# A change to a kernel

A Trainium2 kernel in raw Bass. Each change is traced through the code before it is run; then its result is given, and at the end why.

## The inputs

From the reference program:

~~~python
D_MODEL = 2048
BATCH = 1
SEQ = 512
DEPTH = 1
DEC_BATCH = 8
DEC_SEQ = 8
PAST_LEN = 2048
PAGE_SIZE = 128
A_WINDOWS = (128, 512, 2048)
A_DILATIONS = (1, 4, 16)
A_GROUPS = 3
A_HEADS = 8
A_HEAD_DIM = 128
A_WIDTH = A_HEADS * A_HEAD_DIM
A_QBLOCK = 128
ATT_SCALE = A_HEAD_DIM ** -0.5
SSM_D_INNER = D_MODEL
SSM_HEAD_DIM = 64
SSM_HEADS = SSM_D_INNER // SSM_HEAD_DIM
SSM_GROUPS = 8
SSM_D_STATE = 128
SSM_CONV_W = 4
SSM_CHUNK = 128
SSM_CONV_DIM = SSM_D_INNER + 2 * SSM_GROUPS * SSM_D_STATE
QKV_WIDTH = A_GROUPS * A_WIDTH
IN_SPLITS = (QKV_WIDTH, QKV_WIDTH, QKV_WIDTH, A_WIDTH, SSM_D_INNER, SSM_CONV_DIM, SSM_HEADS, D_MODEL, D_MODEL)
IN_WIDTH = sum(IN_SPLITS)
NORM_EPS = 1e-6
kernel_name = "hybrid_dilated_attn_ssd_step"
_drawn_inputs = setup_inputs
def setup_inputs(seed: int = 0) -> dict:
    key = jax.random.key(seed)
    ks = jax.random.split(key, 24)
    f32 = jnp.float32
    def nrm(k, shape, s):
        return jax.random.normal(k, shape, f32) * s
    wb = [min(w, PAST_LEN) for w in A_WINDOWS]
    kv_shape = lambda n: (DEPTH, DEC_BATCH, n, 2, A_HEADS, A_HEAD_DIM)
    dt0 = jnp.exp(jax.random.uniform(ks[15], (DEPTH, SSM_HEADS), f32, np.log(1e-3), np.log(1e-1)))
    return {
        "x_prompt": nrm(ks[0], (BATCH, SEQ, D_MODEL), 1.0),
        "x_sample": nrm(ks[1], (DEC_BATCH, DEC_SEQ, D_MODEL), 1.0),
        "cache_a_w128": nrm(ks[2], kv_shape(wb[0]), 1.0),
        "cache_a_w512": nrm(ks[3], kv_shape(wb[1]), 1.0),
        "cache_a_w2048": nrm(ks[4], kv_shape(wb[2]), 1.0),
        "state_conv": nrm(ks[5], (DEPTH, DEC_BATCH, SSM_CONV_W - 1, SSM_CONV_DIM), 1.0),
        "state_ssm": nrm(ks[6], (DEPTH, DEC_BATCH, SSM_HEADS, SSM_HEAD_DIM, SSM_D_STATE), 0.1),
        "c_prompt": nrm(ks[7], (BATCH, D_MODEL), 1.0),
        "c_sample": nrm(ks[8], (DEC_BATCH, D_MODEL), 1.0),
        "w_ada": nrm(ks[9], (DEPTH, D_MODEL, 3 * D_MODEL), 0.2 * D_MODEL ** -0.5),
        "b_ada": nrm(ks[10], (DEPTH, 3 * D_MODEL), 0.01),
        "g_pre": 1.0 + nrm(ks[11], (DEPTH, D_MODEL), 0.05),
        "g_post": 1.0 + nrm(ks[12], (DEPTH, D_MODEL), 0.05),
        "w_in": nrm(ks[13], (DEPTH, D_MODEL, IN_WIDTH), D_MODEL ** -0.5),
        "conv_w": nrm(ks[14], (DEPTH, SSM_CONV_W, SSM_CONV_DIM), SSM_CONV_W ** -0.5),
        "conv_b": nrm(ks[16], (DEPTH, SSM_CONV_DIM), 0.01),
        "dt_bias": dt0 + jnp.log(-jnp.expm1(-dt0)),
        "a_log": jnp.log(jax.random.uniform(ks[17], (DEPTH, SSM_HEADS), f32, 1.0, 16.0)),
        "d_skip": 1.0 + nrm(ks[18], (DEPTH, SSM_HEADS), 0.05),
        "g_ssm": 1.0 + nrm(ks[19], (DEPTH, SSM_D_INNER), 0.05),
        "w_o_a": nrm(ks[20], (DEPTH, A_WIDTH, D_MODEL), A_WIDTH ** -0.5),
        "w_o_b": nrm(ks[21], (DEPTH, SSM_D_INNER, D_MODEL), SSM_D_INNER ** -0.5),
        "w_o": nrm(ks[22], (DEPTH, D_MODEL, D_MODEL), D_MODEL ** -0.5),
    }
def setup_inputs(seed=0):
    import zlib
    import numpy as np
    out = dict(_drawn_inputs(seed))
    spreads = {}
    factors = {'g_post': 8.0, 'conv_b': 3.402, 'd_skip': 8.0, 'g_ssm': 8.0, 'w_o_a': 4.46}
    for name, (base, spread) in spreads.items():
        noise = np.random.default_rng([zlib.crc32(name.encode()), seed]).standard_normal(out[name].shape)
        drawn = base * np.exp(spread * noise) if base else spread * noise
        out[name] = __import__('jax').numpy.asarray(drawn.astype(out[name].dtype))
    for name, factor in factors.items():
        out[name] = (out[name] * factor).astype(out[name].dtype)
    return out
~~~

## The kernel

This version passes the check below. Parts that the changes do not touch are left out, as marked.

~~~python
from contextlib import ExitStack
import concourse.bass as bass
from concourse import mybir
F32 = mybir.dt.float32
F32R = mybir.dt.float32r
ACT = mybir.ActivationFunctionType
ALU = mybir.AluOpType
AX = mybir.AxisListType.X
ds = bass.ds
P = 128
D = 2048
KT = D // P
SEQ = 512
NB = 8
NT = 8
SAMP = NB * NT
TOK = SEQ + SAMP
NSEQ = 1 + NB
GROUPS = ((128, 1), (512, 4), (2048, 16))
H = 8
E = 128
AW = H * E
# ... lines 23 to 26 left out
CONV = D + 2 * 8 * 128
COL_DT = COL_XBC + CONV
SH = 32
COL_R = COL_DT + SH
INW = COL_R + 2 * D
CW = 4
SG = 8
HALF = TOK // 2
# ... lines 35 to 40 left out
def shape_constants():
# ... lines 42 to 45 left out
    lag = 4 * i[:, None] + 3 - np.arange(MASK0)[None, :]
# ... lines 47 to 52 left out
    for g, (_, d) in enumerate(GROUPS):
        for q in range(NT):
            dec[0, q, g, 0:8] = np.where(np.arange(8) >= q // d, 0, neg)
            for half in range(2):
                lag = q - (4 * half + np.arange(4))
# ... lines 58 to 67 left out
class Mem:
    def __init__(self, nc, ctx):
        self.nc, self.ctx = nc, ctx
        self.sems = []
# ... lines 72 to 75 left out
    def sem(self, name):
# ... lines 77 to 79 left out
        self.sems.append(self.nc.alloc_semaphore(name=name))
# ... lines 81 to 87 left out
BLOCK0 = HEADS0 + 7 * H + 31
UNITS = ([("q", g, h) for g in (2, 1, 0) for h in range(H)]
# ... lines 90 to 92 left out
for _g in range(SG):
    UNITS += [("x", _g, j) for j in range(4)]
    UNITS += [("s", _g - 1, j) for j in range(2)] if _g else [("r", 0, 30), ("r", 0, 31)]
UNITS += [("s", SG - 1, j) for j in range(2)]
NU1 = len(UNITS)
A0, B0, O0 = NU1, NU1 + KT, NU1 + 2 * KT
UNITS += [(kind, 0, n) for kind in "ABO" for n in range(KT)]
NU = len(UNITS)
KINDS = [kind for kind, _, _ in UNITS]
UNIT = {unit: u for u, unit in enumerate(UNITS)}
NADA = 2 * KT
NGATE = KT
KA = AW // P
STREAM = []
for _u in range(NU):
    STREAM.append(("u", _u))
# ... lines 109 to 114 stand in the diff
    kind, g, n = UNITS[u]
    if kind in "qkv":
        return "qkv".index(kind) * QKV + g * AW + n * E, P
# ... lines 118 to 123 left out
    if kind == "t":
        return COL_DT, SH
    if kind == "r":
        return COL_R + n * P, P
# ... lines 128 to 154 left out
SPLIT_OA, SPLIT_Y, SPLIT_M = KT, KT + KA, 2 * KT + KA
# ... lines 156 to 164 left out
def phase_all(nc, A, S):
    with ExitStack() as ctx:
# ... lines 167 to 169 left out
        raw = m.sb("w_raw", [P, 3, KT, P])
        wh = m.sb("w_hi", [P, 2, KT, P], F32R)
        wl = m.sb("w_lo", [P, 2, KT, P], F32R)
# ... lines 173 to 176 left out
        side = m.sb("side", [P, 18432])
        acc = [m.ps(f"acc{i}", (P, 2, 512)) for i in range(2)]
        ps_t, ps_w, ps_s = m.ps("ps_t"), m.ps("ps_w"), m.ps("ps_s", (P, 1024))
# ... lines 180 to 209 left out
        c32 = side[:, 14944:15456].rearrange("p (k s) -> p k s", s=32)
# ... lines 211 to 238 left out
        Bm = side[0:SAMP, 1920:2944].rearrange("p (b n) -> p b n", b=NB)
        dec2 = side[:, 2944:3968].rearrange("p (a h n) -> p a h n", a=2, h=4)
        El2 = side[:, 3968:4992].rearrange("p (a h n) -> p a h n", a=2, h=4)
        Cs = side[:, 4992:5504].rearrange("p (h n) -> p h n", h=4)
        Sout = side[:, 4992:5248].rearrange("p (j n) -> p j n", j=2)
# ... lines 244 to 251 stand in the diff
        ysq = side[:, 8928:10080].rearrange("p (j t) -> p j t", j=2)
        selr = side[0:27, 8928:9440]
        rst = side[:, 8928:9504]
        yT = side[:, 10080:11232].rearrange("p (j t) -> p j t", j=2)
        xa2 = side[:, 11232:15840].rearrange("p (a q t) -> p a q t", a=2, q=4)
        dr, dn, dtv, seg = (side[0:SH, 13536 + TOK * i:13536 + TOK * (i + 1)] for i in range(4))
        dt_raw = side[0:SH, 10208:10208 + TOK]
        zs = side[:, 15840:16992].rearrange("p (j t) -> p j t", j=2)
        csv = side[0:SH, 15840:15840 + TOK]
        sel = side[:, 16992:17100].rearrange("p (q r) -> p q r", q=4)
        extS = side[:, 17100:17276].rearrange("p (a b t) -> p a b t", a=2, b=NB)
        stc = side[:, 17276:17372].rearrange("p (q b k) -> p q b k", q=4, b=NB)
# ... lines 264 to 267 left out
        dsk = side[:, 17764:17780]
        hv = side[0:SH, 17780:17784]
# ... lines 270 to 275 stand in the diff
        xT = ([raw[:, i, :, :].rearrange("p k n -> p (k n)") for i in range(3)]
              + [side[:, 16384:18432], gpost])
# ... lines 278 to 281 left out
        def sems(*names):
            return [m.sem(n) for n in names]
        c_in, v_in, x_in, const_in = sems("c_in", "v_in", "x_in", "const_in")
        w_in, ra_in = sems("w_in0", "w_in1", "w_in2"), sems("ra_in0", "ra_in1", "ra_in2")
        c_act, c_t, v_t, set_up, pool_set = sems("c_act", "c_t", "v_t", "set_up", "pool_set")
        part_c, part_t = sems("part_c", "part_t")
        ada_used, sq_done, root_done, rstd_done, x_scaled = sems("ada_used", "sq_done", "root_done", "rstd_done", "x_scaled")
        mod_done, h_t, h_m, h_f, a_in, a_hi, a_lo = *sems("mod_done", "h_t", "h_m", "h_f"), sems("a_in0", "a_in1", "a_in2", "a_in3"), *sems("a_hi", "a_lo")
        gate_d, gate_out = sems("gate_d", "gate_out")
        hi, lo, used, evac = sems("hi_done", "lo_done", "mm_done", "evac_done")
        stored = sems("stored0", "stored1")
        tok_t, tok_c, tok_out = sems("tok_t", "tok_c", "tok_out")
        smp_t, smp_c, smp_out = sems("smp_t", "smp_c", "smp_out")
        q_in, d_in, n_in, nq_in = sems("q_in0", "q_in1"), sems("d_in0", "d_in1"), *sems("n_in", "nq_in")
        d_mul, d_sum, n_mul, n_sum = sems("d_mul", "d_sum", "n_mul", "n_sum")
        sm_m, sm_x, sm_e, sm_w = sems("sm_m", "sm_x", "sm_e", "sm_w")
        o_add, fold_t, zd_in, os_g, os_out = sems("o_add", "fold_t", "zd_in", "os_g", "os_out")
        qk_in, va_in, za_in, oa_out = sems("qk_in", "va_in", "za_in", "oa_out")
        at_sc, at_m, at_x, at_e, at_i, at_pt, at_pc, at_o, at_on, at_ot, at_g = sems(
            "at_sc", "at_m", "at_x", "at_e", "at_i", "at_pt", "at_pc", "at_o", "at_on", "at_ot", "at_g")
        copied = m.sem("copied")
        dt_d, dt_a, dt_t, dt_c, cs_out = sems("dt_d", "dt_a", "dt_t", "dt_c", "cs_out")
        st_in, ev_s, cv, xa_s = sems("st_in", "ev_s", "cv", "xa_s")
# ... lines 305 to 311 stand in the diff
        o_t, o_c, fin_in, gg_d, f_sum, f_s, f_d, f_out = sems("o_t", "o_c", "fin_in", "gg_d", "f_sum", "f_s", "f_d", "f_out")
        block = ctx.enter_context(nc.Block())
# ... lines 314 to 323 left out
        def after(eng, sem, n):
            if n > 0:
                eng.wait_ge(sem, n)
# ... lines 327 to 334 left out
        def _(sp):
# ... lines 336 to 338 left out
            for n in range(3):
                sp.dma_start(raw[:, n, :, :].rearrange("p k n -> p (k n)"), A["w_ada_t"][(n % 2) * KT + n // 2]).then_inc(w_in[n], 16)
            r = 0
            for name in ("b_ada", "g_pre", "g_ssm", "conv_b"):
                src = A[name].rearrange("a (r p) -> (a r) p", p=P)
                sp.dma_start(vrows[r:r + src.shape[0], :], src).then_inc(v_in, 16)
                r += src.shape[0]
            sp.dma_start(cwrows, A["conv_w"].rearrange("a k (r p) -> (a k r) p", p=P)).then_inc(v_in, 16)
            for n in range(3, NADA):
                sp.wait_ge(ada_used, n - 2)
# ... lines 349 to 383 stand in the diff
                                 S["rows"][0, :, gi].rearrange("p t e -> p (t e)")).then_inc(q_in[a], 16)
            def key_chunk(j):
# ... lines 386 to 389 left out
            def new_rows(w, a, sem):
                for half in range(2):
                    sp.dma_start(kd[half * 64:half * 64 + 64, a, 0:1536].rearrange("p (g t e) -> p g t e", g=3, e=E),
                                 S["rows"][w, :, :, 4 * half:4 * half + 4, :]).then_inc(sem, 16)
            def new_queries(gi, a):
                for half in range(2):
                    sp.dma_start(qn[half * 64:half * 64 + 64, a, :, :].rearrange("p t e -> p (t e)"),
                                 S["rows"][0, :, gi].rearrange("p t e -> p (t e)")).then_inc(nq_in, 16)
# ... lines 398 to 453 left out
            def attention_loads(half):
                j = half - ATT0
                for h in range(H):
                    if j == 20 * h - 3:
                        last = HEADS0 + 7 * h + 2
# ... lines 459 to 463 left out
                    if j == 20 * h:
# ... lines 465 to 467 left out
                        for gi in range(3):
                            rows = S["kvtok"][:, gi * AW + h * E:gi * AW + (h + 1) * E]
                            order = "(x p) n -> p x n" if gi == 0 else "(p x) n -> p x n"
                            sp.dma_start(vP[:, 4 * gi:4 * gi + 4, :], rows.rearrange(order, x=4)).then_inc(va_in, 16)
                    if j == 20 * h + 4:
                        last = HEADS0 + 7 * h + 6
# ... lines 474 to 477 left out
            def dt_loads(half):
                if half == 2 * BLOCK0 + 2:
# ... lines 480 to 485 left out
                    with nc.allow_non_contiguous_dma(reason="one value a descriptor, once"):
                        for hh in range(2):
                            sp.dma_start(dsk[64 * hh:64 * hh + 64, :], A["d_skip"][0:1, hh:SH:2].to_broadcast((64, KT))).then_inc(const_in, 16)
                if half == 2 * BLOCK0 + 8:
                    sp.wait_ge(dt_d, 5)
                    sp.dma_start(S["csT"], csv).then_inc(cs_out, 16)
            def state_rows(g):
                after(sp, ev_s, 16 * g)
# ... lines 494 to 496 left out
            def log_decays(g, i):
                _, t0, n = SORDER[i]
# ... lines 499 to 515 stand in the diff
                                      (A["s_conv"][0].rearrange("b k c -> (b k) c"), slice(3, 27))):
# ... lines 517 to 537 stand in the diff
                        sp.dma_start(A["p_ssm"][0, 0, 4 * g + 2 * j:4 * g + 2 * j + 2].rearrange("h p n -> (h p) n"), Sout[:, j, :]).then_inc(p_out, 16)
                if o == 21:
                    sp.wait_ge(yn, 2 * g + 2)
                    sp.dma_start(S["ynT"][2 * g * P:(2 * g + 2) * P, :].rearrange("(j p) t -> p j t", p=P), ysq).then_inc(y_out, 16)
            def y_rows(k):
                sp.wait_ge(y_out, 16 * (k // 2 + 1))
                sp.wait_ge(a_in[k % 4], 16 * (k // 4 + 2))
                sp.dma_start(y_raw(k), S["ynT"][k * P:(k + 1) * P, :]).then_inc(a_in[k % 4], 16)
            def out_loads(half):
                if half == 2 * A0 - 4:
                    sp.wait_ge(oa_out, 16 * H)
                    sp.wait_ge(os_out, 16)
                    sp.wait_ge(yd, 10 * (SG - 1))
                    for k in range(4):
                        sp.dma_start(xa2[:, 0, k, :], S["oaT"][k * P:(k + 1) * P, :]).then_inc(a_in[k], 16)
# ... lines 553 to 560 left out
                if half == BASE[SG - 1] + 34:
# ... lines 562 to 565 left out
                    for k in range(KA, KT):
                        y_rows(k)
                for n in range(KT):
                    if half == 2 * (B0 + n) - 1:
                        sp.wait_ge(used, B0)
                        sp.wait_ge(stored[(A0 + n) % 2], 16 * STORES[(A0 + n) % 2][A0 + n])
                        sp.wait_ge(yn, 2 * SG)
                        after(sp, mr_d, 2 * (n - 2) + 1)
                        sp.dma_start(mix[:, n, :], S["maT"][n * P:(n + 1) * P, :]).then_inc(mr_in[n % 2], 16)
                        sp.dma_start(rbs[:, n % KA, :], S["projT"][COL_R + D + n * P:COL_R + D + (n + 1) * P, :]).then_inc(mr_in[n % 2], 16)
                if half == 2 * O0 + 1:
                    sp.wait_ge(a_lo, SPLIT_M + KT)
                    sp.wait_ge(gate_out, 16)
                    sp.dma_start(gpost, A["g_post"][0:1, :].to_broadcast((P, D))).then_inc(fin_in, 16)
                    sp.dma_start(gateP, S["gate"][0:1, :].to_broadcast((P, D))).then_inc(fin_in, 16)
# ... lines 581 to 587 stand in the diff
                if 1 <= u <= NGATE:
                    gate_weights(u - 1)
                if u == 1:
# ... lines 591 to 594 left out
                for half in range(seen(u), seen(u + 1)):
                    if half == 2 * NGATE + 6:
                        sp.wait_ge(gate_d, NGATE)
                        sp.dma_start(S["gate"], grow).then_inc(gate_out, 16)
# ... lines 599 to 601 left out
                    for g in range(SG):
# ... lines 603 to 623 left out
        def _(pool):
            nc.gpsimd.memset(eps, EPS).then_inc(pool_set, 1)
            nc.gpsimd.memset(ones[:, :], 1.0).then_inc(pool_set, 1)
            pieces = [(gi, row, n, b) for b in range(NB) for gi, row, n in
                      [(2, 204 * i, 204) for i in range(10)] + [(1, 168 * i, 168) for i in range(3)] + [(0, 0, 120)]]
            def copy(gi, row, n, b):
                src = cache[gi][b:b + 1, NT + row:NT + row + n, :, :, :].rearrange("b s k h e -> (b s k h e)")
                dst = newbuf[gi][b:b + 1, row:row + n, :, :, :].rearrange("b s k h e -> (b s k h e)")
                pool.dma_start(dst.rearrange("(q x) -> q x", q=16), src.rearrange("(q x) -> q x", q=16)).then_inc(copied, 16)
            def ssm(g, o):
                if o == 4:
                    pool.wait_ge(bt, 5 * g + 1)
                    after(pool, sn_t, 4 * g)
                    if g == 0:
                        pool.wait_ge(const_in, 176)
                    nc.gpsimd.tensor_tensor(Bm, Bt[0:SAMP, 0, :].unsqueeze(1).broadcast_to((SAMP, NB, P)),
                                            owner.unsqueeze(2).broadcast_to((SAMP, NB, P)), ALU.mult).then_inc(bm, 1)
                    pool.wait_ge(bm, g + 1)
# ... lines 642 to 663 stand in the diff
                        sent += 1
# ... lines 665 to 671 stand in the diff
        @block.scalar
        def _(act_e):
            for t in range(4):
# ... lines 675 to 688 left out
            nc.scalar.activation(root[0:SAMP, 4:5], ssq[0:SAMP, 4:5], ACT.Sqrt, bias=eps[0:SAMP, :], scale=1.0 / D).then_inc(root_done, 1)
            for k in range(KT):
                act_e.wait_ge(h_f, k + 1)
# ... lines 692 to 701 stand in the diff
                act_e.wait_ge(tok_t, n + 1)
                if n:
                    act_e.wait_ge(tok_out, HEAD_OUT[u - 1])
                nc.scalar.activation(tokst[:, 0:4, :], ps_t[:, :].rearrange("p (t e) -> p t e", e=E), ACT.Copy).then_inc(tok_c, 1)
                act_e.wait_ge(tok_c, n + 1)
                t0 = 3 if gi == 0 else 0
                act_e.dma_start(outp[gi][:, "qkv".index(kind) - 1, h, :].rearrange("(t p) e -> p t e", p=P), tokst[:, t0:4, :]).then_inc(tok_out, 16)
                if kind == "v":
                    cols = slice(gi * AW + h * E, gi * AW + (h + 1) * E)
                    act_e.dma_start(S["kvtok"][:, cols].rearrange("(t p) e -> p t e", p=P), tokst[:, 0:4, :]).then_inc(tok_out, 16)
            def store_samples(u):
                kind, gi, h = UNITS[u]
                n, w = LAST_ROWS.index(u), "qkv".index(kind)
# ... lines 715 to 854 left out
            def split_oa():
                act_e.wait_ge(used, A0)
                for k in range(KA):
                    act_e.wait_ge(a_in[k % 4], 16 * (k // 4 + 1))
                    src = xa2[:, 0, k, :] if k < 4 else oL[:, k, :].bitcast(F32)
# ... lines 860 to 916 left out
            act_e.wait_ge(tok_out, HEAD_OUT[NU - 1])
            act_e.wait_ge(smp_out, LAST_OUT[NU - 1])
        @block.tensor
        def _(pe):
            ps_h = [a[:, :, :].rearrange("p a n -> p (a n)") for a in acc]
            pe.wait_ge(c_act, 1)
            for k in range(KT):
                mm = nc.tensor.transpose(ps_t[:, k * NSEQ:(k + 1) * NSEQ], cact[:, k * P:(k + 1) * P], ident[0:NSEQ, 0:NSEQ])
            mm.then_inc(c_t, 1)
            pe.wait_ge(v_in, 80)
            nc.tensor.transpose(ps_w[:, 0:112], vrows, ident[0:112, 0:112])
            nc.tensor.transpose(ps_w[:, 128:256], cwrows, ident[:, :]).then_inc(v_t, 1)
            pe.wait_ge(set_up, 2)
# ... lines 930 to 936 stand in the diff
                pe.wait_ge(w_in[n % 3], 16 * (n // 3 + 1))
                if n >= 2:
# ... lines 939 to 947 left out
            def columns(k):
                if k >= 2:
                    pe.wait_ge(h_f, k - 1)
                for t in range(5):
                    n = P if t < 4 else SAMP
                    mm = nc.tensor.transpose(ps_h[k % 2][:, t * P:t * P + n], x[0:n, t, k * P:(k + 1) * P], ident[0:n, 0:n])
                mm.then_inc(h_t, 1)
# ... lines 955 to 962 left out
                    columns(j)
            feature_sums(NADA - 1)
# ... lines 965 to 971 stand in the diff
            def gate_rows(n):
                pe.wait_ge(part_c, NADA + n + 1)
# ... lines 974 to 976 left out
            def multiply(u, half):
                c, cols, kt, kind = u % 2, unit_cols(u)[1], depth(u), KINDS[u]
                if half == 0:
                    pe.wait_ge(lo, u + 1)
                    if u >= 2:
                        free_bank(pe, u - 2)
                out = acc[c][0:cols, half, 0:HALF]
                sl = slice(half * HALF, (half + 1) * HALF)
                first = {A0: SPLIT_OA, B0: SPLIT_Y, O0: SPLIT_M}.get(u) if half == 0 else None
                for k in range(kt):
# ... lines 987 to 991 left out
                    mm = nc.tensor.matmul(out, wl[:, c, k, 0:cols], high, start=False, stop=(k == kt - 1))
                if half == 1:
                    mm.then_inc(used, 1)
            def token_rows(u):
# ... lines 996 to 998 left out
                for t in range(4):
                    mm = nc.tensor.transpose(ps_t[:, t * P:(t + 1) * P], ev[:, u % 2, t * P:(t + 1) * P], ident[:, :])
# ... lines 1001 to 1008 left out
            def attention(half):
# ... lines 1010 to 1013 left out
                if at := step_of(half):
# ... lines 1015 to 1025 left out
                    if step == 2:
                        pe.wait_ge(at_e, n + 1)
                        for y in range(6):
                            mm = nc.tensor.transpose(ps_s[:, y * P:(y + 1) * P], prow[:, y * P:(y + 1) * P], ident[:, :])
                        mm.then_inc(at_pt, 1)
                    if step == 4:
# ... lines 1032 to 1036 left out
                        for y in range(6):
                            vt = y if y < 4 else (4 + r if y == 4 else 8 + r)
                            mm = nc.tensor.matmul(ps_w[:, P:2 * P], pT[:, y, :], vP[:, vt, :], start=(y == 0), stop=(y == 5))
                        mm.then_inc(at_o, 1)
            def fold_halves():
                pe.wait_ge(o_add, 5)
                for t in range(NT):
                    mm = nc.tensor.matmul(ps_t[:, t * SAMP:(t + 1) * SAMP], og[:, 0, t, :], fold[:, :], start=True, stop=True)
                mm.then_inc(fold_t, 1)
            def dt_columns():
                pe.wait_ge(dt_d, 5)
                pe.wait_ge(at_pc, 4 * H)
                for c, t0, n in SORDER:
                    mm = nc.tensor.transpose(Y[0:n, c * SH:(c + 1) * SH], dtv[:, t0:t0 + n], ident[0:SH, 0:SH])
                for c, t0, n in SORDER:
                    mm = nc.tensor.transpose(Z[0:n, c * SH:(c + 1) * SH], csv[:, t0:t0 + n], ident[0:SH, 0:SH])
                mm.then_inc(dt_t, 1)
            def columns_of(g, i):
# ... lines 1055 to 1062 left out
                for q in range(3):
                    mm = nc.tensor.transpose(X[i % 2][0:n, q * P:(q + 1) * P], xa[:, q, t0:t0 + n], ident[:, :])
# ... lines 1065 to 1074 left out
            def outputs(g, i):
# ... lines 1076 to 1078 left out
                if i == 0:
                    after(pe, rt, 2 * g)
# ... lines 1081 to 1089 left out
                for h in range(4):
                    out = Y[64 * (h % 2):64 * (h % 2) + 64, (h // 2) * P:(h // 2) * P + n]
                    mm = nc.tensor.matmul(out, xdt[0:n, i, h, :], dec[0:n, h, 0:n], start=True, stop=(i < 2))
                    if i >= 2:
# ... lines 1094 to 1103 stand in the diff
                    pe.wait_ge(xe, 5 * g + i + 1)
                    if i == 3:
                        pe.wait_ge(sd, 7 * g + 3)
                    else:
                        pe.wait_ge(sn_a, 4 * g + (0, 1, 2, 2, 3)[i])
                    nc.tensor.matmul(Z[:, 0:256], Bt[:, i, :], xde, start=True, stop=True).then_inc(stt, 1)
            def states_new(g, k):
                pe.wait_ge(xe, 5 * g + 1)
                pe.wait_ge(bm, g + 1)
                if k == 0:
                    after(pe, rt, 2 * g)
# ... lines 1115 to 1121 left out
            def ssm(g, o):
                if o == 2:
# ... lines 1124 to 1128 left out
                    for q in range(4):
                        mm = nc.tensor.transpose(X[1][0:27, q * P:(q + 1) * P], sel[:, q, :], ident[:, :])
# ... lines 1131 to 1140 left out
                if o == 17:
                    pe.wait_ge(yd, 10 * g + 10)
                    pe.wait_ge(sd, 7 * g + 7)
                    for j in range(2):
                        mm = nc.tensor.transpose(Y[:, j * P:(j + 1) * P], St[:, j * P:(j + 1) * P], ident[:, :])
                    mm.then_inc(st_t, 1)
                if o == 18:
# ... lines 1148 to 1151 left out
                    for half, bank in enumerate((Y, Z)):
                        for j in range(2):
                            mm = nc.tensor.matmul(bank[:, 0:HALF], ones[:, :], ysq[:, j, half * HALF:(half + 1) * HALF],
                                                  start=(j == 0), stop=(j == 1))
                    mm.then_inc(ss_t, 1)
            def back(v):
# ... lines 1158 to 1161 left out
                for t in range(5):
# ... lines 1163 to 1167 left out
                    mm = nc.tensor.transpose(dst, ev[:, u % 2, t * P:t * P + n], ident[:, :])
# ... lines 1169 to 1196 left out
        def _(dve):
# ... lines 1198 to 1505 left out
            def finished(g, i):
# ... lines 1507 to 1509 left out
                if i == 0:
                    after(dve, yn, 2 * g)
                for j in range(2):
                    STT(yT[:, j, t0:t0 + n], xa[:, j, t0:t0 + n], dsk[:, 2 * g + j:2 * g + j + 1], Y[:, j * P:j * P + n],
                        ALU.mult, ALU.add).then_inc(yd, 1)
                if i == 1:
                    dve.wait_ge(stt, 4 * g + 1)
                    after(dve, st_t, g)
# ... lines 1518 to 1523 left out
                    dve.wait_ge(stt, 4 * g + i)
                    TT(St, St, Z[:, 0:256], ALU.add).then_inc(sd, 1)
# ... lines 1526 to 1532 stand in the diff
                    dve.wait_ge(const_in, 176)
                    dve.wait_ge(os_g, 1)
                    dve.wait_ge(dt_c, 4)
                for i in {2: (0,), 3: (1, 2), 4: (3, 4)}.get(o, ()):
                    c, _, n = SORDER[i]
                    dve.wait_ge(tt, 5 * g + i + 1)
                    after(dve, xe, 5 * g)
                    after(dve, yt, 5 * g)
# ... lines 1541 to 1550 left out
                if o == 14:
                    for j in range(2):
                        for hh in range(2):
                            rows = slice(64 * hh, 64 * hh + 64)
                            TT(yo[rows, j, :], Y[rows, 2 * P + j * SAMP:2 * P + (j + 1) * SAMP], ElS[rows, 2 * j + hh, :], ALU.mult).then_inc(yz, 1)
                if o == 15:
                    dve.wait_ge(yz, 6 * g + 4)
                    dve.wait_ge(yd, 10 * g + 2)
                    TT(yT[:, :, SEQ:TOK], yT[:, :, SEQ:TOK], yo, ALU.add).then_inc(yz, 1)
# ... lines 1560 to 1564 left out
                if o == 19:
                    dve.wait_ge(rt, 2 * g + 2)
                    nc.vector.reciprocal(rst, rst).then_inc(yr, 1)
                    dve.wait_ge(yr, 2 * g + 1)
                    TT(yT, yT, rst.unsqueeze(1).broadcast_to((P, 2, TOK)), ALU.mult).then_inc(yr, 1)
# ... lines 1570 to 1578 stand in the diff
                   ra.rearrange("p (a n) -> p a n", a=2), ALU.mult).then_inc(ma_d, 1)
            def gate_b(n):
                u = B0 + n
# ... lines 1582 to 1584 left out
                if n < 2:
                    dve.wait_ge(stored[c], 16 * STORES[c][A0 + KT - 2 + n])
                else:
                    dve.wait_ge(mr_d, 2 * n - 2)
                TT(ev[:, c, :].rearrange("p (a n) -> p a n", a=2), acc[c][:, :, 0:HALF],
                   rbs[:, n % KA, :].rearrange("p (a n) -> p a n", a=2), ALU.mult).then_inc(mr_d, 1)
# ... lines 1591 to 1595 left out
            def low_oa(k):
                dve.wait_ge(a_hi, SPLIT_OA + k + 1)
                src = xa2[:, 0, k, :] if k < 4 else oL[:, k, :].bitcast(F32)
# ... lines 1599 to 1603 left out
            def copy_out(v):
                dve.wait_ge(o_t, v + 1)
                cols = slice(v * P, (v + 1) * P)
                src, smp = (ps_t[:, :], ps_w[0:SAMP, 0:P]) if v % 2 else (ps_s[:, 0:512], ps_s[0:SAMP, 512:640])
# ... lines 1608 to 1668 left out
            for t in range(5):
                n = P if t < 4 else SAMP
                gg = gateP if t < 4 else gateS
# ... lines 1672 to 1687 left out
def build(nc, A):
    S = {"gate": nc.dram_tensor("gate", (NSEQ, D), F32).ap(),
         "projT": nc.dram_tensor("projT", (INW, TOK), F32).ap(),
         "csT": nc.dram_tensor("csT", (SH, TOK), F32).ap(),
         "ynT": nc.dram_tensor("ynT", (D, TOK), F32).ap(),
         "maT": nc.dram_tensor("maT", (D, TOK), F32).ap(),
         "oaT": nc.dram_tensor("oaT", (AW, TOK), F32).ap(),
         "kvtok": nc.dram_tensor("kvtok", (SEQ, QKV), F32).ap(),
         "rows": nc.dram_tensor("rows", (3, NB * H, 3, NT, E), F32).ap()}
# ... lines 1697 to 1703 left out
    out = {"w_ada_t": tiles(inputs["w_ada"][0]),
           "w_in_t": tiles(np.concatenate([w[:, :COL_DT], w[:, COL_R:]], axis=1)),
           "w_dt_t": np.ascontiguousarray(w[:, COL_DT:COL_R].reshape(KT, P, SH).transpose(1, 0, 2)).reshape(P, KT * SH)}
# ... lines 1707 to 1711 left out
        rows = caches[gi][:, cls:cls + (P - 1) * d + 1:d]
# ... lines 1713 to 1718 left out
    rows = inputs["state_conv"][0].reshape(NB, CW - 1, CONV // P, P)[:, :, order]
# ... lines 1720 to 1723 left out
def kernel(**inputs):
# ... lines 1725 to 1728 left out
    arrays, A = {}, {}
# ... lines 1730 to 1735 left out
    for name, a in arrays.items():
        A[name[3:]] = nc.dram_tensor(name, a.shape, mybir.dt.from_np(a.dtype), kind="ExternalInput").ap()
    for name, shape in OUTS:
        A[name] = nc.dram_tensor(f"out_{name}", shape, F32, kind="ExternalOutput").ap()
# ... lines 1740 to 1742 left out
~~~

## The check

Each version is built for the chip and then run in the instruction-level simulator with its race detector on. The run must end, and the outputs must be finite and agree with the reference within bounds. A version can fail by a data race, a semaphore race, a deadlock, NaN or inf, wrong values, a read of memory that it has not written, or a refusal by the build. The simulator fills memory that was never written with NaN and refuses most reads of bytes that still belong to an earlier tile.

## Change 1, to the kernel above

~~~diff
--- before.py
+++ after.py
@@ -109,6 +109,24 @@
     if 1 <= _u <= NGATE:
         STREAM.append(("g", _u - 1))
 SLOT_OF = {entry: NADA + i for i, entry in enumerate(STREAM)}
+ENTRY = {s: entry for entry, s in SLOT_OF.items()}
+SLOT, BEFORE, LOADS = [], [], []
+_next = [0, 0]
+for _s in range(NADA + len(STREAM)):
+    _kind, _n = ENTRY.get(_s, ("a", _s))
+    _few = _kind == "u" and BLOCK0 <= _n < A0 + 4
+    if _few:
+        _slot = _next[1] % 2
+        _next[1] += 1
+    else:
+        _slot = _next[0] % 3
+        _next[0] += 1
+    _before = [i for i in range(_s) if SLOT[i] == _slot]
+    SLOT.append(_slot)
+    BEFORE.append(_before[-1] if _before else None)
+    LOADS.append(len(_before) + 1)
+SLOT_THIRD = min(_s for _s in range(SLOT_OF["u", BLOCK0], len(SLOT)) if SLOT[_s] == 2)
+THIRD_LAST = max(_s for _s in range(SLOT_OF["u", BLOCK0]) if SLOT[_s] == 2)
 def conv_tile(g, q):
     return (2 * g + q, 2 * g + q, 2 * SG + g, 3 * SG + g)[q]
 def unit_cols(u):
@@ -244,8 +262,7 @@
         CBm = side[:, 5504:5632]
         xde = side[:, 5632:5888].rearrange("p (h q) -> p h q", h=4)
         csr2 = side[:, 5888:6912].rearrange("p (a h n) -> p a h n", a=2, h=4)
-        h0 = side[:, 6912:7936].rearrange("p (b n) -> p b n", b=NB)
-        h0T = side[:, 7936:8448]
+        spare = raw[:, 2, :, :].rearrange("p k n -> p (k n)")
         St = side[:, 8448:8704]
         lastm = side[0:SAMP, 8704:8736].rearrange("p (h b) -> p h b", h=4)
         de42 = side[:, 8736:8744].rearrange("p (a h) -> p a h", a=2)
@@ -270,6 +287,17 @@
         yo = side[:, 17784:17912].rearrange("p (j t) -> p j t", j=2)
         ElS = side[:, 17912:18168].rearrange("p (h t) -> p h t", h=4)
         xds = side[0:SAMP, 18168:18424].rearrange("p (h q) -> p h q", h=4)
+        xa_free = side[:, 11232:13536]
+        def h0(g, j):
+            buf = (xa_free if g == SG - 1 else spare)[:, 0:1024] if j else side[:, 6912:7936]
+            return buf.rearrange("p (b n) -> p b n", b=NB)
+        def hT_buf(g, k):
+            return k % 3 if g == SG - 1 else (4 * g + k) % 3
+        def hT_loads(g, k):
+            return sum(1 for gg in range(g + 1) for kk in range(4) if (gg, kk) <= (g, k) and hT_buf(gg, kk) == hT_buf(g, k))
+        def h0T(g, k):
+            i = hT_buf(g, k)
+            return (xa_free if g == SG - 1 else spare)[:, 512 + 512 * i:1024 + 512 * i] if i else side[:, 7936:8448]
         X, Y, Z = (ps_t, ps_w), ps_s[:, 0:512], ps_s[:, 512:1024]
         outs = [side[:, D * t:D * (t + 1)] for t in range(5)]
         gpost, gateP, gateS = (side[:, D * i:D * (i + 1)] for i in (5, 6, 7))
@@ -305,7 +333,8 @@
         sel_t, sel_c, conv_out, tt, xd, bt = sems("sel_t", "sel_c", "conv_out", "tt", "xd", "bt")
         csr_in, dd, d4, de, el, e4 = sems("csr_in0", "csr_in1"), *sems("dd", "d4", "de", "el", "e4")
         cb_t, cb_m, md, cs, xe, yt, stt, yd, sd = sems("cb_t", "cb_m", "md", "cs", "xe", "yt", "stt", "yd", "sd")
-        hT_in, h0_in, bm, sn_m, sn_t, sn_a, s_out = sems("hT_in", "h0_in", "bm", "sn_m", "sn_t", "sn_a", "s_out")
+        hT_in, h0_in = sems("hT_in0", "hT_in1", "hT_in2"), sems("h0_in0", "h0_in1")
+        bm, sn_m, sn_t, sn_a, s_out = sems("bm", "sn_m", "sn_t", "sn_a", "s_out")
         st_t, st_c, p_out = sems("st_t", "st_c", "p_out")
         yz, ysq_d, ss_t, rt, yr, yn, y_out = sems("yz", "ysq_d", "ss_t", "rt", "yr", "yn", "y_out")
         ma_d, mr_in, mr_d = m.sem("ma_d"), sems("mr_in0", "mr_in1"), m.sem("mr_d")
@@ -349,35 +378,39 @@
                 sp.dma_start(raw[:, n % 3, :, :].rearrange("p k n -> p (k n)"), A["w_ada_t"][(n % 2) * KT + n // 2]).then_inc(w_in[n % 3], 16)
             sp.dma_start(causal[:, :], A["causal"]).then_inc(const_in, 16)
             def slot_free(s):
-                if s - 3 < NADA:
-                    sp.wait_ge(ada_used, s - 2)
+                last = BEFORE[s]
+                if last < NADA:
+                    sp.wait_ge(ada_used, last + 1)
                     return
-                kind, n = STREAM[s - 3 - NADA]
+                kind, n = ENTRY[last]
                 if kind == "u":
                     sp.wait_ge(lo, n + 1)
                     if KINDS[n] == "A":
                         sp.wait_ge(ma_d, n - A0 + 1)
+                    if s == SLOT_THIRD:
+                        sp.wait_ge(yt, 5 * (SG - 1))
+                        sp.wait_ge(s_out, 32 * (SG - 1))
                 else:
                     sp.wait_ge(ada_used, NADA + n + 1)
             def weights(u):
                 s, kind = SLOT_OF["u", u], KINDS[u]
                 slot_free(s)
-                slot, n = raw[:, s % 3, :, :].rearrange("p k n -> p (k n)"), UNITS[u][2]
+                slot, n = raw[:, SLOT[s], :, :].rearrange("p k n -> p (k n)"), UNITS[u][2]
                 if kind == "t":
-                    sp.dma_start(raw[:, s % 3, :, 0:SH], A["w_dt_t"].rearrange("p (k n) -> p k n", n=SH)).then_inc(w_in[s % 3], 16)
+                    sp.dma_start(raw[:, SLOT[s], :, 0:SH], A["w_dt_t"].rearrange("p (k n) -> p k n", n=SH)).then_inc(w_in[SLOT[s]], 16)
                 elif kind == "A":
-                    sp.dma_start(slot[:, 0:KA * P], A["w_o_a_t"][n]).then_inc(w_in[s % 3], 16)
-                    sp.dma_start(slot[:, KA * P:KA * P + TOK], S["projT"][COL_R + n * P:COL_R + (n + 1) * P, :]).then_inc(ra_in[s % 3], 16)
+                    sp.dma_start(slot[:, 0:KA * P], A["w_o_a_t"][n]).then_inc(w_in[SLOT[s]], 16)
+                    sp.dma_start(slot[:, KA * P:KA * P + TOK], S["projT"][COL_R + n * P:COL_R + (n + 1) * P, :]).then_inc(ra_in[SLOT[s]], 16)
                 elif kind in "BO":
-                    sp.dma_start(slot, A["w_o_b_t" if kind == "B" else "w_o_t"][n]).then_inc(w_in[s % 3], 16)
+                    sp.dma_start(slot, A["w_o_b_t" if kind == "B" else "w_o_t"][n]).then_inc(w_in[SLOT[s]], 16)
                 else:
                     n = unit_cols(u)[0]
                     n = n // P if n < COL_DT else (n - SH) // P
-                    sp.dma_start(slot, A["w_in_t"][n]).then_inc(w_in[s % 3], 16)
+                    sp.dma_start(slot, A["w_in_t"][n]).then_inc(w_in[SLOT[s]], 16)
             def gate_weights(n):
                 s = SLOT_OF["g", n]
                 slot_free(s)
-                sp.dma_start(raw[:, s % 3, :, :].rearrange("p k n -> p (k n)"), A["w_ada_t"][2 * KT + n]).then_inc(w_in[s % 3], 16)
+                sp.dma_start(raw[:, SLOT[s], :, :].rearrange("p k n -> p (k n)"), A["w_ada_t"][2 * KT + n]).then_inc(w_in[SLOT[s]], 16)
             def query_rows(gi, a):
                 for half in range(2):
                     sp.dma_start(qd[half * 64:half * 64 + 64, a, :, :].rearrange("p t e -> p (t e)"),
@@ -499,17 +532,30 @@
                 after(sp, d4, 7 * g + (0, 0, 3, 4, 5)[i])
                 after(sp, el, 4 * g + (0, 0, 1, 1, 2)[i])
                 sp.dma_start(csr2[:, i % 2, :, 0:n], S["csT"][4 * g:4 * g + 4, t0:t0 + n].unsqueeze(0).to_broadcast((P, 4, n))).then_inc(csr_in[i % 2], 16)
+            def spare_free(g, i):
+                if g == 0 and i:
+                    sp.wait_ge(lo, ENTRY[THIRD_LAST][1] + 1)
+                if g == SG - 1 and i:
+                    sp.wait_ge(a_lo, SPLIT_OA + 4)
+            def carried(g, k):
+                older = [(gg, kk) for gg in range(g + 1) for kk in range(4) if (gg, kk) < (g, k) and hT_buf(gg, kk) == hT_buf(g, k)]
+                if older:
+                    sp.wait_ge(yt, 5 * older[-1][0] + older[-1][1] + 1)
+                spare_free(g, hT_buf(g, k))
+                sp.dma_start(h0T(g, k), A["state_t"][g, k]).then_inc(hT_in[hT_buf(g, k)], 16)
             def old_states(g, j):
-                sp.dma_start(h0, A["state_ssm"][0, :, 4 * g + 2 * j:4 * g + 2 * j + 2].rearrange("b h p n -> (h p) b n")).then_inc(h0_in, 16)
+                after(sp, s_out, 16 * (2 * g + j - 1))
+                spare_free(g, j)
+                sp.dma_start(h0(g, j), A["state_ssm"][0, :, 4 * g + 2 * j:4 * g + 2 * j + 2].rearrange("b h p n -> (h p) b n")).then_inc(h0_in[j], 16)
             def new_states(g, j):
                 sp.wait_ge(sn_a, 4 * g + 2 * j + 2)
-                sp.dma_start(A["s_ssm"][0, :, 4 * g + 2 * j:4 * g + 2 * j + 2].rearrange("b h p n -> (h p) b n"), h0).then_inc(s_out, 16)
+                sp.dma_start(A["s_ssm"][0, :, 4 * g + 2 * j:4 * g + 2 * j + 2].rearrange("b h p n -> (h p) b n"), h0(g, j)).then_inc(s_out, 16)
             def ssm_loads(g, o):
                 if g == 0 and o == 0:
                     sp.wait_ge(cs_out, 16)
                     sp.wait_ge(os_out, 16)
-                if o in (1, 3, 5, 7, 9):
-                    log_decays(g, o // 2)
+                if o in (1, 3, 6, 8, 10):
+                    log_decays(g, (1, 3, 6, 8, 10).index(o))
                 if o == 3:
                     sp.wait_ge(sel_c, g + 1)
                     for dst, rows in ((A["p_conv"][0].rearrange("b k c -> (b k) c"), slice(0, 3)),
@@ -517,21 +563,16 @@
                         for q, n in ((0, 2), (2, 1), (3, 1)):
                             c0 = conv_tile(g, q) * P
                             sp.dma_start(dst[:, c0:c0 + n * P], selr[rows, q * P:(q + n) * P]).then_inc(conv_out, 16)
-                if o in (4, 8, 10, 12):
-                    k = (4, 8, 10, 12).index(o)
-                    after(sp, yt, 5 * g + (k if k else -1))
-                    sp.dma_start(h0T, A["state_t"][g, k]).then_inc(hT_in, 16)
-                if o == 4 and g == 0:
+                if o in (3, 5, 7, 9):
+                    carried(g, o // 2 - 1)
+                if o == 4:
                     old_states(g, 0)
-                if o == 11:
+                if o == 8:
+                    old_states(g, 1)
+                if o == 12:
                     new_states(g, 0)
-                    sp.wait_ge(s_out, 16 * (2 * g + 1))
-                    old_states(g, 1)
-                if o == 17:
+                if o == 18:
                     new_states(g, 1)
-                    if g + 1 < SG:
-                        sp.wait_ge(s_out, 16 * (2 * g + 2))
-                        old_states(g + 1, 0)
                 if o == 18:
                     sp.wait_ge(st_c, g + 1)
                     for j in range(2):
@@ -581,7 +622,8 @@
                     for b in range(NB):
                         sp.dma_start(gateS[b * NT:(b + 1) * NT, :], S["gate"][b + 1:b + 2, :].to_broadcast((NT, D))).then_inc(fin_in, 16)
             def seen(u):
-                return max(0, 2 * min(u, NGATE + 2) - 4, 2 * u - (8 if u < A0 + 3 else 4))
+                lag = 8 if u < BLOCK0 else 6 if u < A0 + 2 else 2 if u < A0 + 4 else 4
+                return max(0, 2 * min(u, NGATE + 2) - 4, 2 * u - lag)
             for u in range(NU + 4):
                 if u < NU:
                     weights(u)
@@ -642,22 +684,26 @@
                 if o in (6, 12):
                     j = o // 12
                     pool.wait_ge(el, 4 * g + 1)
-                    pool.wait_ge(h0_in, 16 * (2 * g + j + 1))
+                    pool.wait_ge(h0_in[j], 16 * (g + 1))
                     for hh in range(2):
                         rows = slice(64 * hh, 64 * hh + 64)
-                        nc.gpsimd.tensor_tensor(h0[rows, :, :], h0[rows, :, :],
+                        nc.gpsimd.tensor_tensor(h0(g, j)[rows, :, :], h0(g, j)[rows, :, :],
                                                 ElS[rows, 2 * j + hh, NT - 1:SAMP:NT].unsqueeze(2).broadcast_to((64, NB, P)),
                                                 ALU.mult).then_inc(sn_m, 1)
                     pool.wait_ge(sn_m, 4 * g + 2 * j + 2)
-            sent = 0
-            for u in range(NU):
+            def weights_low(u):
                 cols = unit_cols(u)[1]
                 s, kt = SLOT_OF["u", u], depth(u)
                 pool.wait_ge(hi, u + 1)
                 if u >= 2:
                     pool.wait_ge(used, u - 1)
-                nc.gpsimd.tensor_tensor(wl[:, u % 2, 0:kt, 0:cols], raw[:, s % 3, 0:kt, 0:cols],
+                nc.gpsimd.tensor_tensor(wl[:, u % 2, 0:kt, 0:cols], raw[:, SLOT[s], 0:kt, 0:cols],
                                         wh[:, u % 2, 0:kt, 0:cols].bitcast(F32), ALU.subtract).then_inc(lo, 1)
+            sent = 0
+            weights_low(0)
+            for u in range(NU):
+                if u + 1 < NU:
+                    weights_low(u + 1)
                 if 1 <= u < 11 or 85 <= u < A0 or B0 <= u:
                     if sent < len(pieces):
                         copy(*pieces[sent])
@@ -665,7 +711,7 @@
                 for half in (2 * u, 2 * u + 1):
                     for g, o in ssm_steps(half):
                         if o in (4, 6, 12):
-                            pool.wait_ge(lo, u + 1)
+                            pool.wait_ge(lo, min(u + 2, NU))
                         ssm(g, o)
             assert sent == len(pieces)
             pool.wait_ge(copied, 16 * len(pieces))
@@ -692,10 +738,10 @@
                 nc.scalar.activation(hH[:, k, :], hF[:, k % 2, :], ACT.Copy).then_inc(a_hi, 1)
             def high(u):
                 s, cols, kt = SLOT_OF["u", u], unit_cols(u)[1], depth(u)
-                act_e.wait_ge(w_in[s % 3], 16 * (s // 3 + 1))
+                act_e.wait_ge(w_in[SLOT[s]], 16 * (LOADS[s]))
                 if u >= 2:
                     act_e.wait_ge(used, u - 1)
-                nc.scalar.activation(wh[:, u % 2, 0:kt, 0:cols], raw[:, s % 3, 0:kt, 0:cols], ACT.Copy).then_inc(hi, 1)
+                nc.scalar.activation(wh[:, u % 2, 0:kt, 0:cols], raw[:, SLOT[s], 0:kt, 0:cols], ACT.Copy).then_inc(hi, 1)
             def store_rows(u):
                 kind, gi, h = UNITS[u]
                 n = HEAD_ROWS.index(u)
@@ -930,7 +976,7 @@
             def partial_sums(src, n):
                 for k in range(KT):
                     q = 32 * (k % 4)
-                    mm = nc.tensor.matmul(ps_s[q:q + 32, (n % 2) * 512:(n % 2) * 512 + P], c32[:, k, :], raw[:, src % 3, k, :],
+                    mm = nc.tensor.matmul(ps_s[q:q + 32, (n % 2) * 512:(n % 2) * 512 + P], c32[:, k, :], raw[:, SLOT[src], k, :],
                                           start=(k < 4), stop=(k >= KT - 4))
                 mm.then_inc(ada_used, 1)
             def modulation(n):
@@ -965,7 +1011,7 @@
             columns(KT - 1)
             def gate(n):
                 s = SLOT_OF["g", n]
-                pe.wait_ge(w_in[s % 3], 16 * (s // 3 + 1))
+                pe.wait_ge(w_in[SLOT[s]], 16 * (LOADS[s]))
                 if n >= 2:
                     pe.wait_ge(part_c, NADA + n - 1)
                 partial_sums(s, n)
@@ -1094,10 +1140,10 @@
                         mm = nc.tensor.matmul(out, St[:, h * 64:(h + 1) * 64], Cs[:, h, :], start=False, stop=True)
                 if i < 4:
                     j = i // 2
-                    pe.wait_ge(hT_in, 16 * (4 * g + i + 1))
+                    pe.wait_ge(hT_in[hT_buf(g, i)], 16 * hT_loads(g, i))
                     for b4 in range(4):
                         b = 4 * (i % 2) + b4
-                        mm = nc.tensor.matmul(Y[:, 2 * P + j * SAMP + b * NT:2 * P + j * SAMP + (b + 1) * NT], h0T[:, b4 * P:(b4 + 1) * P],
+                        mm = nc.tensor.matmul(Y[:, 2 * P + j * SAMP + b * NT:2 * P + j * SAMP + (b + 1) * NT], h0T(g, i)[:, b4 * P:(b4 + 1) * P],
                                               xa[:, 3, SEQ + b * NT:SEQ + (b + 1) * NT], start=True, stop=True)
                 mm.then_inc(yt, 1)
                 if i:
@@ -1526,7 +1572,7 @@
             def states_add(g, k):
                 dve.wait_ge(sn_m, 4 * g + 2 * (k // 2) + 2)
                 dve.wait_ge(sn_t, 4 * g + k + 1)
-                hv4 = h0[:, 4 * (k % 2):4 * (k % 2) + 4, :].rearrange("p b n -> p (b n)")
+                hv4 = h0(g, k // 2)[:, 4 * (k % 2):4 * (k % 2) + 4, :].rearrange("p b n -> p (b n)")
                 TT(hv4, hv4, Z, ALU.add).then_inc(sn_a, 1)
             def ssm(g, o):
                 if g == 0 and o == 2:
@@ -1570,9 +1616,9 @@
             def gate_a(n):
                 u = A0 + n
                 s, c = SLOT_OF["u", u], u % 2
-                ra = raw[:, s % 3, :, :].rearrange("p k n -> p (k n)")[:, KA * P:KA * P + TOK]
+                ra = raw[:, SLOT[s], :, :].rearrange("p k n -> p (k n)")[:, KA * P:KA * P + TOK]
                 dve.wait_ge(used, u + 1)
-                dve.wait_ge(ra_in[s % 3], 16 * sum(1 for v in range(A0, u + 1) if SLOT_OF["u", v] % 3 == s % 3))
+                dve.wait_ge(ra_in[SLOT[s]], 16 * sum(1 for v in range(A0, u + 1) if SLOT[SLOT_OF["u", v]] == SLOT[s]))
                 if n >= 2:
                     dve.wait_ge(stored[c], 16 * STORES[c][u - 2])
                 TT(ev[:, c, :].rearrange("p (a n) -> p a n", a=2), acc[c][:, :, 0:HALF],
~~~

### Trace

1. Hunks in order.
 - Slot tables SLOT, BEFORE, LOADS; SLOT_THIRD, THIRD_LAST.
 - `h0`, `h0T` become functions over `side`, `spare` (raw slot 2) and `xa_free` (side 11232:13536).
 - `hT_in` becomes three semaphores, `h0_in` two.
 - `slot_free`, `weights`, `gate_weights` use the tables.
 - `spare_free`, `carried`, `old_states`, `new_states` and step numbers in `ssm_loads`.
 - `seen` gets new lags.
 - Pool's `weights_low` runs one unit ahead; its `lo` self-wait moves.
 - ACT `high`, PE `partial_sums`, `gate`, `outputs`, DVE `states_add`, `gate_a` follow the names.

2. Slot numbers. The input tiles number 72 + 8 + 16 + 32 + 1 + 32 = 161, so A0 = 161, B0 = 177, O0 = 193, NU = 209. Block g has six units and two trail, so BLOCK0 = 161 - 50 = 111. NADA = 32, with 16 gate entries in front: unit 111 is s = 159, and 159 % 3 = 0. Units 111 to 164 alternate slots 0, 1 and end on 1. Unit 165 takes 0, 166 takes 1, 167 takes 2. Before 165 stands 163; before 166 stands 164; before 167 stands s = 158, which is unit 110. Thus SLOT_THIRD is unit 167 and THIRD_LAST is 158. The first three s have BEFORE = None, but `slot_free` is only called from s = 32. For s < 159, BEFORE is s - 3 and LOADS is s // 3 + 1, as before.

3. Do all readers use the same slot? `high`, `weights_low`, `partial_sums`, `gate`, `gate_a` all index SLOT. `LOADS[s]` counts the loads of that slot up to and including s. Each load waits until the slot's previous one was consumed, so no two loads share a `w_in` in flight. The `ra_in` sum filters by SLOT and A units precede it in order. Closed.

4. Who else writes slot 2 from unit 111 on? `h0(g,1)` takes spare 0:1024, `h0T` takes 1024:1536 and 1536:2048. That is 2048 exactly, disjoint. First use: `sp.wait_ge(lo, ENTRY[THIRD_LAST][1] + 1)` gives lo >= 111, so Pool has read unit 110, and ACT before it through `hi`. Return to weights: unit 167 waits yt >= 35, all of PE's outputs through group 6, and s_out >= 224, fourteen stores. Pool and DVE work on `h0(6,1)` precedes its store through `sn_a`. Closed.

5. Can the shared `s_out` be met by the wrong store? `new_states(g,0)` and `(g,1)` both add 16, and the old wait after each store is gone. The Trainium skill's DMA page warns that two DMAs in flight on one semaphore can satisfy a lower threshold early. `old_states(g,0)` waits 16*(2g-1). If store 2g had already been issued, that would be a fault. Is it? Blocks are six units, 12 halves, apart. The z units of g come after the x units of g+1, about 16 halves after x of g is complete, while the gating with z follows o = 15. This fits one step per half with groups offset by 12: o = 18 of g falls on o = 6 of g+1. So at o = 4 of g+1 exactly 2g+1 stores are out, and the wait 16*(2g+1) is the full count. The store `(g,1)` follows, and o = 8 waits 16*(2g+2), again everything issued. The step table itself is left out, but under this spacing each threshold is a total.

6. Does the s_out wait guard the buffer? `h0(g,0)` was last stored as number 2g-1; the wait covers it. `h0(g,1)` was stored as number 2g; the wait 32g covers it. For the last unit, s_out at 224 was already reached at `old_states(7,1)`, or counts only fourteen issued stores.

7. `h0T`. Buffer (4g+k)%3: loads (0,0..3) go to 0, 1, 2, 0. The fourth waits yt >= 1, the end of PE's output 0, which read the old content. Group 6 uses 0, 1, 2, 0; group 7 uses k % 3 = 0, 1, 2, 0. (7,0) finds (6,3) as older: yt >= 34. Each `hT_in` has one load in flight, and `hT_loads` counts from 1. At g = 0 `hT_loads(0,3)` = 2, matching the second load of buffer 0. Closed.

8. Group 7 in `xa_free`. The region is xa2[:,0], 2304 columns, with 2048 used. Group 7 computes in xa2[:,1], 13536 onward. `out_loads` at half 318 first puts oaT there, after yd >= 70; `spare_free(7,i)` waits a_lo >= SPLIT_OA + 4, which follows ACT's and DVE's reads of k = 0..3. Can SP wait before half 318? The x units of group 7 are 153 to 156, ending at half 313, so o = 5 is at half 319 or later. `split_oa` needs unit 160 finished, with its weights long issued. Output 0 needs only buffer 0, loaded at o = 3. No printed cycle.

9. Who overwrites `xa_free` after group 7? `gpost` (10240:12288) and `gateP` come at half 2*O0+1 without a printed s_out wait. The store `(7,1)` reads 11232:12256. The old `h0` at 6912 likewise had no printed wait after its last store, though `outs` overwrites it. The wait for the final store is therefore in left-out lines; whether it stands on SP before every reuse (possibly lines 562 to 565) cannot be read. This stays a residual risk.

10. `seen`. u = 110: 212; 111: 216; 162: 318; 163: 324; 164: 326; 165: 326; 166: 328. Ranges are contiguous and no half is skipped or repeated. weights(163) waits ma_d >= 1 for unit 161; SP has by then run halves through 323, all of unit 161. For u in the block, weights(u) waits lo of u-2, and halves through 2u-7 are issued, all of unit u-4. Pool issues `weights_low(u-2)` after the steps of u-4, whose loads are out. The position of ACT's `high` in its loop is left out.

11. Pool one ahead. `weights_low(u+1)` waits used >= u, unit u-1, which finishes without Pool's steps of unit u. It overwrites wl[(u+1)%2], last read by unit u-1. The self-wait lo >= min(u+2, NU) equals what has been issued; at the last u it is 209. `h0_in[j]` waits 16*(g+1), one load a group on each. Inputs are fp32 and all operands lie in SBUF, legal for Pool.

12. `log_decays` at (1,3,6,8,10) keeps the same waits, one step later for i >= 2. SP is not held between by anything needing those loads: `carried(g,1)` and `(g,2)` wait on the previous group, and `(g,3)` on output 0, which uses only decay 0.

13. Weighing. The riskiest new access is the reuse of h0 with two stores on `s_out`; the line `after(sp, s_out, 16 * (2 * g + j - 1))` closes it, since each value is the full number issued. Remaining doubt lies with the last store out of `xa_free` and the left-out step table. The forecast is a pass.

Verdict before the run: it passes the check (chance of passing: 72 in 100).

### Result

The version passed the check.

## Why change 1 passed

A near version failed with a semaphore race:

~~~text
SemaphoreRace: PE (I-19629) waits for semaphore $212 hT_in >= 32, which can be met by SP (I-766) (incremented it to 32) and also by SP (I-782) (incremented it to 64): on hardware the wait may pass after either.
~~~

From that version to this one:

~~~diff
--- before.py
+++ after.py
@@ -294,4 +294,6 @@
         def hT_buf(g, k):
             return k % 3 if g == SG - 1 else (4 * g + k) % 3
+        def hT_loads(g, k):
+            return sum(1 for gg in range(g + 1) for kk in range(4) if (gg, kk) <= (g, k) and hT_buf(gg, kk) == hT_buf(g, k))
         def h0T(g, k):
             i = hT_buf(g, k)
@@ -332,5 +334,6 @@
         csr_in, dd, d4, de, el, e4 = sems("csr_in0", "csr_in1"), *sems("dd", "d4", "de", "el", "e4")
         cb_t, cb_m, md, cs, xe, yt, stt, yd, sd = sems("cb_t", "cb_m", "md", "cs", "xe", "yt", "stt", "yd", "sd")
-        hT_in, h0_in, bm, sn_m, sn_t, sn_a, s_out = sems("hT_in", "h0_in", "bm", "sn_m", "sn_t", "sn_a", "s_out")
+        hT_in, h0_in = sems("hT_in0", "hT_in1", "hT_in2"), sems("h0_in0", "h0_in1")
+        bm, sn_m, sn_t, sn_a, s_out = sems("bm", "sn_m", "sn_t", "sn_a", "s_out")
         st_t, st_c, p_out = sems("st_t", "st_c", "p_out")
         yz, ysq_d, ss_t, rt, yr, yn, y_out = sems("yz", "ysq_d", "ss_t", "rt", "yr", "yn", "y_out")
@@ -540,9 +543,9 @@
                     sp.wait_ge(yt, 5 * older[-1][0] + older[-1][1] + 1)
                 spare_free(g, hT_buf(g, k))
-                sp.dma_start(h0T(g, k), A["state_t"][g, k]).then_inc(hT_in, 16)
+                sp.dma_start(h0T(g, k), A["state_t"][g, k]).then_inc(hT_in[hT_buf(g, k)], 16)
             def old_states(g, j):
                 after(sp, s_out, 16 * (2 * g + j - 1))
                 spare_free(g, j)
-                sp.dma_start(h0(g, j), A["state_ssm"][0, :, 4 * g + 2 * j:4 * g + 2 * j + 2].rearrange("b h p n -> (h p) b n")).then_inc(h0_in, 16)
+                sp.dma_start(h0(g, j), A["state_ssm"][0, :, 4 * g + 2 * j:4 * g + 2 * j + 2].rearrange("b h p n -> (h p) b n")).then_inc(h0_in[j], 16)
             def new_states(g, j):
                 sp.wait_ge(sn_a, 4 * g + 2 * j + 2)
@@ -682,5 +685,5 @@
                     j = o // 12
                     pool.wait_ge(el, 4 * g + 1)
-                    pool.wait_ge(h0_in, 16 * (2 * g + j + 1))
+                    pool.wait_ge(h0_in[j], 16 * (g + 1))
                     for hh in range(2):
                         rows = slice(64 * hh, 64 * hh + 64)
@@ -1138,5 +1141,5 @@
                 if i < 4:
                     j = i // 2
-                    pe.wait_ge(hT_in, 16 * (4 * g + i + 1))
+                    pe.wait_ge(hT_in[hT_buf(g, i)], 16 * hT_loads(g, i))
                     for b4 in range(4):
                         b = 4 * (i % 2) + b4
~~~

The change lets several `h0T` loads be in flight, so the most fragile place is their completion count. `carried` makes the load for (0,3) wait only for `yt` >= 1, the end of PE's output 0. The load for (0,2) goes to another buffer and waits for no output of this group. Neither is ordered after PE's wait before output 1, nor after the increment of the load for (0,1), which that wait counts.

The near version counted every load on one `hT_in`. PE's wait for 32 was meant for the second load, yet another increment could meet it. The message names I-766 reaching 32 and I-782 reaching 64; the latter is likely the fourth load, (0,3).

Here `hT_in[hT_buf(g, i)]` is one semaphore per buffer, and `hT_loads` counts only that buffer's loads. A reload of the same buffer waits for its reader's `yt`, and that reader had already waited for the earlier load. Each threshold therefore has one increment that can meet it.

`h0_in` was split in the same way, because `old_states(g, 1)` at step 8 no longer waits for the first half's store; a failure there was not run.

The race rule comes from the message. The Trainium skill's page on DMA gives the chip's side: two DMAs in flight on one semaphore can pass a wait early, so each in-flight slot needs its own.

The trace in hindsight. The forecast was right. Step 7 decided it: "Each `hT_in` has one load in flight", with yt >= 1 before (0,3) and yt >= 34 before (7,0), both of which recount.

Step 12 is false where it says "`carried(g,1)` and `(g,2)` wait on the previous group": at g = 0 `older` is empty, and they wait for `lo` >= 111 through `spare_free`. Step 10 is false for the first two units of the block where it says "weights(u) waits lo of u-2": `BEFORE` is still s - 3 there, so units 111 and 112 wait on units 108 and 109. Those waits are earlier ones, so its conclusion stands.

Steps 5 and 8 guessed the left-out step table. Step 9 guessed that a left-out line waits for the last store. The pass settles these doubts for the simulator only. Step 11 gave the `h0_in[j]` count without asking whether loads overlap.

To carry over. When a change adds buffers so that DMA loads overlap, check for every wait on a shared load semaphore whether a later load is ordered neither after that wait nor after the increments that it counts, and if so whether each buffer has its own semaphore and count.
